# A change to a kernel

A Trainium2 kernel in raw Bass. Each change is traced through the code before it is run; then its result is given, and at the end why.

## The inputs

From the reference program:

~~~python
D_MODEL = 1024
BATCH = 1
SEQ = 256
DEPTH = 1
A_HEADS = 8
A_HEAD_DIM = 64
A_WIDTH = A_HEADS * A_HEAD_DIM
DILATED_PATTERNS = ((128, 1), (512, 4), (2048, 16))
BAND_BLOCK = 128
B_HEADS = 4
QK_NOPE_DIM = 128
QK_ROPE_DIM = 64
QK_HEAD_DIM = QK_NOPE_DIM + QK_ROPE_DIM
V_HEAD_DIM = 128
Q_LORA_RANK = 256
KV_LORA_RANK = 256
B_WIDTH = B_HEADS * V_HEAD_DIM
ROPE_THETA = 10000.0
Q_BLOCK = 128
MIX_WIDTH = A_WIDTH + B_WIDTH
IN_PROJ_WIDTH = 3 * A_WIDTH + Q_LORA_RANK + KV_LORA_RANK + QK_ROPE_DIM
NUM_BUCKETS = 32
MAX_DISTANCE = 2048
N_EXPERTS = 32
TOP_K = 4
D_FF = D_MODEL
SWIGLU_LIMIT = 7.0
SWIGLU_ALPHA = 1.702
EXPERT_BLOCK = 256
RMS_EPS = 1e-6
kernel_name = 'hybrid_dilated_mla_moe_block'
_drawn_inputs = setup_inputs
def setup_inputs(seed: int = 0) -> dict:
    key = jax.random.key(seed)
    ks = jax.random.split(key, 20)
    f32 = jnp.float32
    def nrm(k, shape, scale):
        return jax.random.normal(k, shape, f32) * scale
    def gain(k, shape):
        return 1.0 + 0.02 * jax.random.normal(k, shape, f32)
    L = DEPTH
    return {
        'x': nrm(ks[0], (BATCH, SEQ, D_MODEL), 1.0),
        'attn_norm_g': gain(ks[1], (L, D_MODEL)),
        'w_in': nrm(ks[2], (L, D_MODEL, IN_PROJ_WIDTH), D_MODEL ** -0.5),
        'a_q_norm_g': gain(ks[3], (L, A_HEAD_DIM)),
        'a_k_norm_g': gain(ks[4], (L, A_HEAD_DIM)),
        'rel_bias': nrm(ks[5], (NUM_BUCKETS, A_HEADS), 0.5),
        'q_a_norm_g': gain(ks[6], (L, Q_LORA_RANK)),
        'w_q_b': nrm(ks[7], (L, Q_LORA_RANK, B_HEADS * QK_HEAD_DIM), Q_LORA_RANK ** -0.5),
        'kv_a_norm_g': gain(ks[8], (L, KV_LORA_RANK)),
        'w_kv_b': nrm(ks[9], (L, KV_LORA_RANK, B_HEADS * (QK_NOPE_DIM + V_HEAD_DIM)), KV_LORA_RANK ** -0.5),
        'b_q_norm_g': gain(ks[10], (L, QK_HEAD_DIM)),
        'b_k_norm_g': gain(ks[11], (L, QK_HEAD_DIM)),
        'w_out': nrm(ks[12], (L, MIX_WIDTH, D_MODEL), MIX_WIDTH ** -0.5),
        'ffn_norm_g': gain(ks[13], (L, D_MODEL)),
        'router_w': nrm(ks[14], (L, D_MODEL, N_EXPERTS), D_MODEL ** -0.5),
        'router_b': nrm(ks[15], (L, N_EXPERTS), 0.01),
        'w_gate_up': nrm(ks[16], (L, N_EXPERTS, D_MODEL, 2 * D_FF), D_MODEL ** -0.5),
        'b_gate_up': nrm(ks[17], (L, N_EXPERTS, 2 * D_FF), 0.02),
        'w_down': nrm(ks[18], (L, N_EXPERTS, D_FF, D_MODEL), D_FF ** -0.5),
        'b_down': nrm(ks[19], (L, N_EXPERTS, D_MODEL), 0.02),
    }
def setup_inputs(seed=0):
    import zlib
    import numpy as np
    out = dict(_drawn_inputs(seed))
    spreads = {}
    factors = {'attn_norm_g': 3.108,
     'a_q_norm_g': 2.935,
     'a_k_norm_g': 6.662,
     'q_a_norm_g': 4.427,
     'b_q_norm_g': 3.984,
     'b_k_norm_g': 4.424,
     'b_gate_up': 5.194,
     'b_down': 21.341,
     'kv_a_norm_g': 3.209,
     'ffn_norm_g': 2.863,
     'router_b': 10.185}
    for name, (base, spread) in spreads.items():
        noise = np.random.default_rng([zlib.crc32(name.encode()), seed]).standard_normal(out[name].shape)
        drawn = base * np.exp(spread * noise) if base else spread * noise
        out[name] = jnp.asarray(drawn.astype(out[name].dtype))
    for name, factor in factors.items():
        out[name] = (out[name] * factor).astype(out[name].dtype)
    return out
~~~

## The kernel

This version passes the check below. Parts that the changes do not touch are left out, as marked.

~~~python
from contextlib import ExitStack
import numpy as np
import concourse.bass as bass
from concourse import mybir
F32 = mybir.dt.float32
BF16 = mybir.dt.bfloat16
I32 = mybir.dt.int32
ALU = mybir.AluOpType
ACT = mybir.ActivationFunctionType
AX = mybir.AxisListType.X
P = 128
SEQ, D = 256, 1024
TT = SEQ // P
KD = D // P
HALF = 512
# ... lines 16 to 22 left out
EXPERTS, TOP_K, FF = 32, 4, 1024
LIMIT, ALPHA = 7.0, 1.702
EPS = 1e-6
BUCKETS, MAX_DIST = 32, 2048
NEG = -1e30
LOW = -3e38
SLOT = 64
# ... lines 30 to 33 left out
NCHUNK, DCHUNK = 4, 2
def constants():
    eye = np.eye(P, dtype=np.float32)
    iota = np.tile(np.arange(1, 65, dtype=np.float32), (P, 1))
    before = np.triu(np.ones((P, P), np.float32), 1)
# ... lines 39 to 42 left out
    ang = np.arange(SEQ, dtype=np.float32)[:, None] * inv[None, :]
# ... lines 44 to 52 left out
    half = BUCKETS // 2
    log_b = half + (np.log(df / half) / np.float32(np.log(MAX_DIST / half)) * half).astype(np.int32)
    bucket = np.where(d < half, np.maximum(d, 0), np.minimum(log_b, BUCKETS - 1))
# ... lines 56 to 62 left out
class Steps:
    def __init__(self, sem, names):
        self.sem, self.names, self.next = sem, list(names), 0
        assert len(set(self.names)) == len(self.names)
    def at(self, name):
        return self.names.index(name) + 1
    def done(self, name, instruction):
        assert self.names[self.next] == name, (self.names[self.next], name)
        self.next += 1
        instruction.then_inc(self.sem, 1)
def layer_kernel(nc, x, attn_norm_g, w_in, a_q_norm_g, a_k_norm_g, rel_bias, q_a_norm_g, w_q_b, kv_a_norm_g,
                 w_kv_b, b_q_norm_g, b_k_norm_g, w_out, ffn_norm_g, router_w, router_b, w_gate_up, b_gate_up,
                 w_down, b_down, c_all, c_rel, out):
    with ExitStack() as ctx:
        def sb(name, shape, dt=F32):
            return ctx.enter_context(nc.sbuf_tensor(name, shape, dt))
        def sem(name):
            return ctx.enter_context(nc.semaphore(name))
        ring = sb("ring", [P, 2 * KD * 2 * FF])
        dring = sb("dring", [P, 2 * KD * D])
        GU = [ring[:, b * KD * 2 * FF:(b + 1) * KD * 2 * FF].rearrange("p (k n) -> p k n", k=KD) for b in range(2)]
        DN = [dring[:, b * KD * D:(b + 1) * KD * D].rearrange("p (k n) -> p k n", k=KD) for b in range(2)]
        late = dring[:, KD * D:]
        xs = late[:, 4096:6144].rearrange("p (t n) -> p t n", t=TT)
        hn = sb("hn", [P, TT, D])
        work = sb("work", [P, 4352])
        ident = sb("ident", [P, P])[:, :]
        iota = sb("iota", [P, 64])[:, :]
        eye3 = sb("eye3", [P, EXPERTS])[:, :]
        b_gu = sb("b_gu", [P, HALF])[:, :]
# ... lines 93 to 97 left out
        onehot = sb("onehot", [P, 2, SLOT])
# ... lines 99 to 108 left out
        GT, y_flat, xe_flat, sel_flat, selG_flat, hT, gu_flat = (wcut(n) for n in (256, 1024, 1024, 256, 256, 512, 1024))
        assert w0 == 4352
        y_sb = y_flat.rearrange("p (h n) -> p h n", h=2)
        xeT = xe_flat.rearrange("p (k j) -> p k j", k=KD)
        sel = sel_flat.rearrange("p (t j) -> p t j", t=TT)
        selG = selG_flat.rearrange("p (t j) -> p t j", t=TT)
        g_sb, u_sb = gu_flat[:, 0:512], gu_flat[:, 512:1024]
        sqw = work[:, 0:1280]
        zeros = y_flat[:, 0:HALF]
# ... lines 118 to 121 left out
        hT_last = xe_flat[:, 0:512]
        w_router = hT[:, 0:256].rearrange("p (k e) -> p k e", k=KD)
        k_rot = hT[:, 256:384].rearrange("p (t r) -> p t r", t=TT)
        gq_rope, gk_rope = hT[:, 384:448], hT[:, 448:512]
        causal = gu_flat[:, 0:256]
        cos2 = gu_flat[:, 256:384].rearrange("p (t r) -> p t r", t=TT)
        sin2 = gu_flat[:, 384:512].rearrange("p (t r) -> p t r", t=TT)
        before, ones = gu_flat[:, 640:768], gu_flat[:, 768:896]
        row_id, expert_id = gu_flat[:, 896:897], gu_flat[:, 897:897 + EXPERTS]
# ... lines 131 to 148 left out
        qTa = tcut(4 * SEQ).rearrange("p (h t) -> p h t", h=4)
        kTa = tcut(4 * SEQ).rearrange("p (h t) -> p h t", h=4)
        qTn = tcut(4 * SEQ).rearrange("p (h t) -> p h t", h=4)
        kTn = tcut(4 * SEQ).rearrange("p (h t) -> p h t", h=4)
        qTr = tcut(4 * SEQ)[:, 0:2 * SEQ].rearrange("p (h t) -> p h t", h=2)
        kTr = tcut(4 * SEQ)[:, 0:2 * SEQ].rearrange("p (h t) -> p h t", h=2)
        bias_a = tcut(A_HEADS * SEQ).rearrange("p (h t) -> p h t", h=A_HEADS)
# ... lines 156 to 170 left out
        mixT = [late[:, 6144 + t * D:6144 + (t + 1) * D].rearrange("p (k t) -> p k t", k=KD) for t in range(TT)]
# ... lines 172 to 203 left out
        rel_pos = [rcut(TT) for _ in range(2)]
        slot_gate = [rcut(TT) for _ in range(2)]
        R = gu_flat
# ... lines 207 to 217 left out
        PAIR = 2 * SLOT
        FINE = 3
        y_out = ring[:, 0:2 * D].rearrange("p (t n) -> p t n", t=TT)
        bank = [ctx.enter_context(nc.psum_tensor(f"bank{i}", [P, HALF], F32)) for i in range(8)]
# ... lines 222 to 238 left out
        place_of = {(t, h): (n, j) for n, (t, hs) in heads_of.items() for j, h in enumerate(hs)}
# ... lines 240 to 247 left out
        ps_gate, ps_up, ps_a, ps_b = (bank[(len(jobs) + n) % 8] for n in range(4, 8))
        jobs += [(n, "dve", n if n[:4] != "rank" else f"posr{n[4]}") for n in tail]
        tail_done = ("oP00", "oP10", "hT00", "oP01", "hT10", "hT01", "oP11a", "lg0", "oP11b", "rank0", "oP11", "hT11", "lg1", "rank1")
        job_at = {n: i for i, (n, _, _) in enumerate(jobs)}
        def bank_of(name):
            return bank[bank_at[job_at[name]]]
        gate_of, up_of, down_of = (ps_gate, ps_a), (ps_up, ps_b), (ps_up, ps_a)
        y_acc = [[bank_of(f"oP{t}{h}") for h in range(2)] for t in range(TT)]
        pe_steps, dve_steps, act_steps, pool_steps = sem("pe_steps"), sem("dve_steps"), sem("act_steps"), sem("pool_steps")
        def first_home(k):
            ps, k0 = (ps_gate, 0) if k < 2 else (ps_a, 2) if k < 6 else (ps_b, 6)
            return ps, (k - k0) * PAIR
        PE = Steps(pe_steps, list(first_done) + [n for n, _, _ in jobs[:-len(tail)] if n not in first_done] + list(tail_done) + ["cnt", "cum", "gateT", "table"])
# ... lines 261 to 270 left out
        DVE = Steps(dve_steps,
                    ["busy", "gA", "xT00", "xT01", "rx0", "rel", "xT10", "xT11", "rx1", "rc0", "gB", "ga", "gb", "cT0", "rc1", "cT1"]
                    + [f"{n}{t}" for t in range(2) for n in ("sumq", "rq", "sumk", "addk", "rk", "sumA", "rAq", "rAk", "nscale", "kpe", "kscale")]
                    + [f"{n}{t}" for t in range(2) for n in ("tnq", "taq")]
                    + [f"s0h{h}" for h in range(0, 4)] + ["max00"] + [f"s0h{h}" for h in range(4, 8)] + ["max01"]
                    + [f"s0h{h}" for h in range(8, 12)] + ["max02"]
# ... lines 277 to 289 left out
        POOL = Steps(pool_steps,
                     ["half", "px0", "px1"]
                     + [f"{n}{t}" for t in range(2) for n in ("pc", "gk", "kc", "ks1", "ks2", "kadd")]
                     + [f"{n}{t}" for t in range(2) for n in ("gq", "qc", "qs1", "qs2", "qadd", "pq", "pk", "pa")]
                     + ["n00", "n01", "n02", "n10", "n11", "zero_G", "p20", "p21", "zero_y"])
        ld = {n: sem("ld_" + n) for n in ("x0", "x0b", "x1", "g_attn", "gains", "ident", "const", "wCK0", "wCK1", "wCK2", "wCK3", "wCK4", "wCK6", "wQ", "wV", "lora", "rel", "small", "wout0", "wout1",
                                          "bias_a", "b_gu", "b_dn", "gain_pk")}
        st_rev, st_bias = sem("st_rev"), sem("st_bias")
        st_out = sem("st_out")
        gu_loaded = [[sem(f"gu_loaded{b}{c}") for c in range(NCHUNK)] for b in range(2)]
        dn_loaded = [sem(f"dn_loaded{b}") for b in range(2)]
        gu_last = [[sem(f"gu_last{b}{c}") for c in range(NCHUNK)] for b in range(2)]
        gu_used, dn_used = sem("gu_used"), sem("dn_used")
        select_steps, sel_ready, onehot_ready = sem("select_steps"), sem("sel_ready"), sem("onehot_ready")
        xet_done, xet_ready = sem("xet_done"), sem("xet_ready")
        xet_first_done, xet_first_ready = sem("xet_first_done"), sem("xet_first_ready")
        gu_first, gu_half = sem("gu_first"), sem("gu_half")
        gt_done, gt_ready = sem("gt_done"), sem("gt_ready")
        gate_ready, up_ready, upgate_ready = sem("gate_ready"), sem("up_ready"), sem("upgate_ready")
# ... lines 309 to 316 stand in the diff
            return t[:, c * (KD // NCHUNK):(c + n) * (KD // NCHUNK), :]
        def gu_dram(e, c, n=1):
            w = w_gate_up[e] if isinstance(e, int) else w_gate_up[bass.ds(e, 1)].rearrange("a d f -> (a d) f")
            return w.rearrange("(p k) f -> p k f", k=KD)[:, c * (KD // NCHUNK):(c + n) * (KD // NCHUNK), :]
        def dn_whole(e):
            w = w_down[e] if isinstance(e, int) else w_down[bass.ds(e, 1)].rearrange("a d f -> (a d) f")
            return w.rearrange("(p k) f -> p k f", p=P)
        def dn_dram(e, c):
            return dn_whole(e)[:, c * (KD // DCHUNK):(c + 1) * (KD // DCHUNK), :]
        def dn_fill(b, c):
            return DN[b][:, c * (KD // DCHUNK):(c + 1) * (KD // DCHUNK), :]
        SLABS = ((0, 1), (1, 1), (2, 1), (3, 1), (4, 2), (6, 2))
        block = ctx.enter_context(nc.Block())
        @block.sync
        def _(sp):
            w_rows = w_in[0].rearrange("(k p) n -> p k n", p=P)
            w_out_rows = w_out[0].rearrange("(k p) n -> p k n", p=P)
            sp.dma_start(xs[:, 0, 0:HALF], x[0, 0:P, 0:HALF]).then_inc(ld["x0"], 16)
            sp.dma_start(xs[:, 0, HALF:D], x[0, 0:P, HALF:D]).then_inc(ld["x0b"], 16)
            for k, n in SLABS:
                sp.dma_start(w_ce[:, k:k + n], w_rows[:, k:k + n, C_COL:IN_W]).then_inc(ld[f"wCK{k}"], 16)
                sp.dma_start(w_k[:, k:k + n], w_rows[:, k:k + n, 512:1024]).then_inc(ld[f"wCK{k}"], 16)
                if k == 4:
                    sp.dma_start(xs[:, 1, :], x[0, P:SEQ, :]).then_inc(ld["x1"], 16)
            sp.dma_start(iota, c_all[:, P:P + 64]).then_inc(ld["const"], 16)
            sp.dma_start(eye3, c_all[:, P + 64:C_SMALL]).then_inc(ld["const"], 16)
            sp.dma_start(gu_flat[:, 0:C_ALL_W - C_SMALL], c_all[:, C_SMALL:]).then_inc(ld["const"], 16)
# ... lines 344 to 347 left out
            for j in range(4):
                sp.dma_start(b_raw[j * EXPERTS:(j + 1) * EXPERTS, :], b_gate_up[0][:, j * HALF:(j + 1) * HALF]).then_inc(ld["b_gu"], 16)
            sp.dma_start(w_out_sb[0], w_out_rows[:, :, 0:HALF]).then_inc(ld["wout0"], 16)
            sp.dma_start(w_out_sb[1], w_out_rows[:, :, HALF:D]).then_inc(ld["wout1"], 16)
# ... lines 352 to 365 left out
            def first_down(b, c, k0, n):
                sp.dma_start(dn_fill(b, c)[:, k0:k0 + n, :], dn_dram(b, c)[:, k0:k0 + n, :]).then_inc(dn_loaded[b], 16)
# ... lines 368 to 390 left out
            def fetch_first():
# ... lines 392 to 400 left out
                for n in range(2 * DCHUNK):
                    b, c = n // DCHUNK, n % DCHUNK
                    sp.wait_ge(dn_used, n + 1)
                    sp.dma_start(dn_fill(b, c), dn_dram(e[b], c)).then_inc(dn_loaded[b], 16)
            def fetch(i, fine):
                e = [expert(i * 2 + (b + 2)) for b in range(2)]
                m = 1 if fine else 2
                for b in range(2):
                    for c in range(0, NCHUNK, m):
                        sp.wait_ge(gu_used, i * (2 * NCHUNK) + (b * NCHUNK + c + m))
                        sp.dma_start(fill(GU[b], c, m), gu_dram(e[b], c, m)).then_inc(gu_loaded[b][c - c % 2], 16)
                for b in range(2):
                    if fine:
                        for c in range(DCHUNK):
                            sp.wait_ge(dn_used, i * (2 * DCHUNK) + (b * DCHUNK + c + 1))
                            sp.dma_start(dn_fill(b, c), dn_dram(e[b], c)).then_inc(dn_loaded[b], 16)
                    else:
                        sp.wait_ge(dn_used, i * (2 * DCHUNK) + (b + 1) * DCHUNK)
                        sp.dma_start(DN[b], dn_whole(e[b])).then_inc(dn_loaded[b], 16)
            def fetch_last(i):
                e = [expert(i * 2 + (b + 2)) for b in range(2)]
                for b in range(2):
# ... lines 423 to 433 stand in the diff
            sp.wait_ge(dve_steps, DVE.at("main_e"))
            with sp.Fori(1, FINE) as i:
                fetch(i, True)
# ... lines 437 to 447 stand in the diff
            def begin(name):
                n = job_at[name]
                last_here = [m for m in range(n) if bank_at[m] == bank_at[n]][-1:]
                for m in last_here:
                    _, engine, step = jobs[m]
                    if engine == "dve":
                        pe.wait_ge(dve_steps, DVE.at(step))
                    else:
                        pe.wait_ge(act_steps, ACTS.at(step))
                return bank_of(name)
            def keep_busy(columns):
                nc.tensor.matmul(bank[7][:, 0:columns], zeros[:, 0:P], zeros[:, 0:columns], start=True, stop=True)
            pe.wait_ge(dve_steps, DVE.at("busy"))
            keep_busy(HALF)
            keep_busy(3 * P)
            pe.wait_ge(ld["ident"], 16)
            pe.wait_ge(ld["g_attn"], 16)
            b = begin("gA")
            PE.done("gA", nc.tensor.transpose(b[:, 0:8], gr_a, ident[0:8, 0:8]))
            def turn_in(t):
                pe.wait_ge(ld[f"x{t}"], 16)
                for g in range(2):
# ... lines 470 to 472 left out
                    for j in range(4):
                        last = nc.tensor.transpose(b[:, j * P:(j + 1) * P], xs[:, t, (4 * g + j) * P:(4 * g + j + 1) * P], ident)
# ... lines 475 to 480 left out
            def latent(t):
                pe.wait_ge(dve_steps, DVE.at(f"cT{t}"))
                for name, k0, w, n0, n in (("qba", 0, wqb, 0, 384), ("qbb", 0, wqb, 384, 384), ("kva", 2, wkvb, 0, 512), ("kvb", 2, wkvb, 512, 512)):
                    b = begin(f"{name}{t}")
                    for k in range(2):
                        last = nc.tensor.matmul(b[:, 0:n], cT[:, k0 + k, t * P:(t + 1) * P], w[:, k, n0:n0 + n], start=k == 0, stop=k == 1)
# ... lines 487 to 496 left out
            def turn_latent(t):
                b = begin(f"cT{t}")
                pe.wait_ge(act_steps, ACTS.at(f"pE{t}"))
                for j in range(4):
                    last = nc.tensor.transpose(b[:, j * P:(j + 1) * P], pr[:, t, C_COL + j * P:C_COL + (j + 1) * P], ident)
# ... lines 502 to 514 left out
            for k0, n in SLABS:
                slab(1, k0, n, banks)
                if k0 == 3:
                    pe.wait_ge(ld["gains"], 16 * GAIN_DMAS)
                    b = begin("gB")
                    PE.done("gB", nc.tensor.transpose(b[:, 0:16], gr, ident[0:16, 0:16]))
# ... lines 521 to 531 left out
            def turn(name, blocks):
                b = begin(name)
                for j, src in enumerate(blocks):
                    last = nc.tensor.transpose(b[:, j * P:(j + 1) * P], src, ident)
# ... lines 536 to 547 left out
            def scores(t, even, odd):
# ... lines 549 to 553 left out
                for pair in zip(*(heads_of[n][1] for n in (even, odd))):
                    outs = [banks[place_of[t, h][0]][:, place_of[t, h][1] * nk:(place_of[t, h][1] + 1) * nk] for h in pair]
                    if pair[0] < A_HEADS:
                        for n, h, o in zip((even, odd), pair, outs):
                            r = slice(64 * (h % 2), 64 * (h % 2) + 64)
                            last[n] = nc.tensor.matmul(o, qTa[r, h // 2, t * P:(t + 1) * P], kTa[r, h // 2, 0:nk], start=True, stop=True)
                    else:
                        for h, o in zip(pair, outs):
                            nc.tensor.matmul(o, qTn[:, h - A_HEADS, t * P:(t + 1) * P], kTn[:, h - A_HEADS, 0:nk], start=True, stop=False)
                        for n, h, o in zip((even, odd), pair, outs):
                            g = h - A_HEADS
                            r = slice(64 * (g % 2), 64 * (g % 2) + 64)
# ... lines 566 to 575 left out
            for g in range(3):
                pe.wait_ge(pool_steps, POOL.at(f"n0{g}"))
# ... lines 578 to 627 left out
            def turn_x(t, g):
                pe.wait_ge(dve_steps, DVE.at(f"oP{t}{g}"))
                turn(f"hT{t}{g}", [xs[:, t, (4 * g + j) * P:(4 * g + j + 1) * P] for j in range(4)])
            def logits(t, ks, b):
                for k in ks:
                    if k % 4 == 0:
                        pe.wait_ge(dve_steps, DVE.at(f"hT{t}{k // 4}"))
# ... lines 635 to 656 left out
            def gather(blocks):
                for k in blocks:
                    o = (ps_a if k < KD // 2 else ps_b)[:, (k % 4) * PAIR:(k % 4 + 1) * PAIR]
# ... lines 660 to 662 left out
            def gather_first(blocks, t):
                for k in blocks:
                    ps, at = first_home(k)
                    last = nc.tensor.matmul(ps[:, at:at + PAIR], hn[:, t, k * P:(k + 1) * P], sel[:, t, :], start=False, stop=t == TT - 1,
                                            skip_group_check=True)
# ... lines 668 to 679 left out
            nc.tensor.matmul(ps_gate[:, 2 * PAIR:4 * PAIR], ident, hn[:, 0, 0:SEQ], start=False, stop=True, skip_group_check=True)
# ... lines 681 to 684 left out
            def scatter():
                for t in range(TT):
                    for h in range(2):
                        nc.tensor.matmul(y_acc[t][h][:, :], GT[:, t * P:(t + 1) * P], y_sb[:, h, :],
                                         start=False, stop=False, skip_group_check=True)
            def add_bias(b):
                for u, ps in enumerate((gate_of[b], up_of[b])):
                    for h in range(2):
                        rows = slice((2 * u + h) * EXPERTS, (2 * u + h + 1) * EXPERTS)
                        nc.tensor.matmul(ps[64 * h:64 * h + 64, :], onehot[rows, b, :], b_gu[rows, :], start=False, stop=False,
                                         tile_position=(rows.start, 64 * h))
            def half_columns(w, h):
                return w.rearrange("p (q h c) -> p q h c", h=2, c=4)[:, :, h, :]
            def gate_up_rows(b, rows):
                for k in rows:
                    for u, ps in enumerate((gate_of[b], up_of[b])):
                        for h in range(2):
                            last = nc.tensor.matmul(ps[64 * h:64 * h + 64, :], xeT[:, k, b * SLOT:(b + 1) * SLOT],
# ... lines 703 to 727 left out
            def turn_hidden(n):
                pe.wait_ge(h_ready, n + 1)
                for c in range(4):
                    last = nc.tensor.transpose(ps_gate[:, c * P:(c + 1) * P], g_sb[:, c * P:(c + 1) * P], ident)
                last.then_inc(t_done, 1)
            def place_rows(i):
                pe.wait_ge(sel_ready, i * 2 + 1)
                pe.wait_ge(up_ready, i * 2 + 2)
                for t in range(TT):
                    last = nc.tensor.transpose(ps_b[:, t * P:(t + 1) * P], selG[:, t, :], ident)
                last.then_inc(gt_done, 1)
            def down(b):
                for c in range(DCHUNK):
                    for k in range(4):
                        o = k * P + c * SLOT
                        for h in range(2):
                            last = nc.tensor.matmul(down_of[b][64 * h:64 * h + 64, :], hT[:, o:o + SLOT], DN[b][:, c * 4 + k, h * HALF:(h + 1) * HALF],
                                                    start=c == 0 and k == 0, stop=c == DCHUNK - 1 and k == 3)
                    last.then_inc(dn_used, 1)
            def down_both(i, dn_count):
# ... lines 748 to 752 left out
                pe.wait_ge(sel_ready, i * 2 + 2)
# ... lines 754 to 760 left out
            def first_pair():
# ... lines 762 to 777 left out
                for t in range(TT):
                    last = nc.tensor.transpose(gate_ps[:, t * P:(t + 1) * P], gate[:, t, :], ident)
# ... lines 780 to 792 left out
                place_rows(0)
                down_both(0, 64)
            def pair_of_experts(i, fine):
# ... lines 796 to 806 left out
                place_rows(i)
                down_both(i, i * 32 + 64 if fine else (i + 7) * 16)
            cnt_ps, cum_ps, table_ps = ps_b[0:EXPERTS, 0:1], ps_b[0:EXPERTS, 8:9], ps_b[:, 64:64 + 3 * MORE]
            gate_ps = ps_a[0:EXPERTS, 0:SEQ]
            pe.wait_ge(act_steps, ACTS.at("b_gu"))
            def last_pair(i):
                gate_up_last(i, 0, range(0, 2))
                pe.wait_ge(onehot_ready, i * 2 + 1)
                add_bias(0)
                gate_up_last(i, 0, range(2, 4))
                pe.wait_ge(y_ready, i * 2 + 1)
                scatter()
                gate_up_last(i, 1, range(0, 2))
                pe.wait_ge(onehot_ready, i * 2 + 2)
                add_bias(1)
# ... lines 822 to 846 stand in the diff
            turns_less = pe.value_load(turns[0:1, 0:1], min_val=EXPERTS // 2 - 1, max_val=(EXPERTS + MAX_MORE) // 2 - 1)
            with pe.Fori(1, FINE + 1) as i:
                pair_of_experts(i, True)
# ... lines 850 to 864 stand in the diff
                act.wait_ge(act_steps, ACTS.at(name))
            act.dma_start(ident, c_all[:, 0:P]).then_inc(ld["ident"], 16)
            act.dma_start(gr_a, attn_norm_g[0].rearrange("(k p) -> k p", p=P)).then_inc(ld["g_attn"], 16)
            def square_x(t):
                act.wait_ge(ld[f"x{t}"], 16)
                if t == 0:
                    act.wait_ge(ld["x0b"], 16)
                ACTS.done(f"sqx{t}", nc.scalar.activation(sq[:, 0:D], xs[:, t, :], ACT.Square, scale=float(D) ** -0.5, accum_out=r_x[:, t:t + 1]))
                own(f"sqx{t}")
            square_x(0)
            act.dma_start(rel_tab, c_rel[:, :]).then_inc(ld["rel"], 16)
            act.dma_start(rel_sb, rel_bias[:, :]).then_inc(ld["rel"], 16)
            for at, g, n in ((0, ffn_norm_g, 8), (8, q_a_norm_g, 2), (10, kv_a_norm_g, 2)):
                act.dma_start(gr[at:at + n, :], g[0].rearrange("(k p) -> k p", p=P)).then_inc(ld["gains"], 16)
            for at, g in ((12, a_q_norm_g), (13, a_k_norm_g)):
# ... lines 880 to 889 left out
            def scaled(name, o, n, r):
                act.wait_ge(pe_steps, PE.at(name))
                ACTS.done(name, nc.scalar.activation(o, bank_of(name)[:, 0:n], ACT.Copy, scale=r))
# ... lines 893 to 911 left out
            act.dma_start(bias_a, bass.AP(dram_bias, P - 1, [[A_HEADS * 384 - 1, P], [384, A_HEADS], [1, SEQ]])).then_inc(ld["bias_a"], 16)
# ... lines 913 to 934 left out
            def copied(name, o, i):
                act.wait_ge(pe_steps, PE.at(name))
                ACTS.done(name, nc.scalar.activation(o, i, ACT.Copy))
# ... lines 938 to 940 left out
            for t in range(TT):
                cols = slice(t * P, (t + 1) * P)
                copied(f"tnk{t}", kTn[:, :, cols], of(f"tnk{t}"))
                copied(f"trq{t}", qTr[:, :, cols], of(f"trq{t}", 2))
                copied(f"trk{t}", kTr[:, :, cols], of(f"trk{t}", 2))
                copied(f"tak{t}", kTa[:, :, cols], of(f"tak{t}"))
# ... lines 947 to 953 left out
            for g in range(3):
                copied(f"P0{g}", probT0[:, g * 512:(g + 1) * 512], bank_of(f"P0{g}")[:, :])
            exponentials(1, range(8, 12))
            scaled("pV1", pr[:, 1, 1024:1536], 512, r_x[:, 1:2])
            copied("vA0", mixT[0][:, 0:4, :], of("vA0"))
            for g in range(0, 6, 2):
                copied(f"P1{g}", probT1[g], bank_of(f"P1{g}")[:, :])
            copied("vA1", mixT[1][:, 0:4, :], of("vA1"))
            act.wait_ge(ld["b_gu"], 64)
            for u in range(2):
                for h in range(2):
                    for part in range(2):
                        rows = slice((2 * u + h) * EXPERTS, (2 * u + h + 1) * EXPERTS)
                        raw = b_raw[(2 * u + part) * EXPERTS:(2 * u + part + 1) * EXPERTS, :].rearrange("p (q h c) -> p q h c", h=2, c=4)
                        last = nc.scalar.activation(b_gu[rows, part * 256:(part + 1) * 256].rearrange("p (q c) -> p q c", c=4),
                                                    raw[:, :, h, :], ACT.Copy)
            ACTS.done("b_gu", last)
            act.dma_start(ffn_gain_pk[:, :], ffn_norm_g[0].rearrange("(p k) -> p k", k=KD)).then_inc(ld["gain_pk"], 16)
            def square(t, g):
                act.wait_ge(dve_steps, DVE.at(f"oP{t}{g}"))
                half = slice(g * HALF, (g + 1) * HALF)
                ACTS.done(f"sq2_{t}{g}", nc.scalar.activation(hn[:, t, half], xs[:, t, half], ACT.Square, scale=float(D) ** -0.5,
                                                              accum_out=ss_2[:, t, g:g + 1]))
            def normalise(t):
                own(f"sq2_{t}1")
                act.wait_ge(pool_steps, POOL.at(f"p2{t}"))
                ACTS.done(f"hn{t}", nc.scalar.activation(hn[:, t, :].rearrange("p (k q) -> p k q", k=KD), xs[:, t, :].rearrange("p (q k) -> p k q", k=KD),
                                                         ACT.Copy, scale=r_2[:, t:t + 1]))
# ... lines 982 to 996 left out
            nc.scalar.activation(GT[0:EXPERTS, :], ps_a[0:EXPERTS, 0:SEQ], ACT.Copy).then_inc(y_ready, 1)
# ... lines 998 to 1000 left out
            def turned_hidden(n, o):
                act.wait_ge(t_done, n + 1)
                nc.scalar.activation(o, ps_gate[:, :], ACT.Copy).then_inc(hT_ready, 1)
            def rows_placed(i):
                act.wait_ge(gt_done, i + 1)
                nc.scalar.activation(GT, ps_b[:, 0:SEQ], ACT.Copy).then_inc(gt_ready, 1)
            def expert_rows(b, n):
                act.wait_ge(dn_used, (n + 1) * DCHUNK)
                for h in range(2):
                    last = nc.scalar.activation(y_sb[64 * b:64 * b + 64, h, :], down_of[b][64 * h:64 * h + 64, :], ACT.Copy)
                last.then_inc(y_ready, 1)
            def pair_of_experts(i):
                sigmoid(0, i * 2)
                turned_hidden(i * 2, hT)
                sigmoid(1, i * 2 + 1)
                rows_placed(i)
                expert_rows(0, i * 2)
                turned_hidden(i * 2 + 1, hT)
                expert_rows(1, i * 2 + 1)
            def last_pair(i):
                sigmoid(0, i * 2)
                turned_hidden(i * 2, hT)
                sigmoid(1, i * 2 + 1)
# ... lines 1024 to 1037 stand in the diff
            with act.Fori(1, turns_less) as i:
                pair_of_experts(i)
            last_pair(turns_less)
        @block.vector
        def _(dve):
            V = nc.vector
            def own(name):
                dve.wait_ge(dve_steps, DVE.at(name))
            def ps(name, rows=P):
                dve.wait_ge(pe_steps, PE.at(name))
                return bank_of(name)[0:rows, :]
            def mean(name, r, add, times):
                DVE.done(name, V.tensor_scalar(r, r, add, times, ALU.add, ALU.mult))
            def with_gain(name, o, at, n=4):
                src = ps(name)[:, 0:512].rearrange("p (k t) -> p k t", k=4)
                g = gains[:, at:at + 4].unsqueeze(2).to_broadcast([P, 4, P])
                DVE.done(name, V.tensor_tensor(o, src, g, ALU.mult))
            DVE.done("busy", V.memset(zeros, 0.0))
            DVE.done("gA", V.tensor_copy(gains[:, 0:8], ps("gA")[:, 0:8]))
# ... lines 1057 to 1070 left out
            DVE.done("rel", V.tensor_tensor(rel_rev, ps("rel", A_HEADS)[:, 0:384], rel_tab[0:A_HEADS, 384:768], ALU.add))
# ... lines 1072 to 1074 left out
            DVE.done("gB", V.tensor_copy(gains[:, 8:24], ps("gB")[:, 0:16]))
# ... lines 1076 to 1107 left out
            for t in range(TT):
                cols = slice(t * P, (t + 1) * P)
                DVE.done(f"tnq{t}", V.tensor_scalar(qTn[:, :, cols], ps(f"tnq{t}").rearrange("p (h t) -> p h t", h=4), gain_b, None, ALU.mult))
                DVE.done(f"taq{t}", V.tensor_scalar(qTa[:, :, cols], ps(f"taq{t}").rearrange("p (h t) -> p h t", h=4), gain_a, None, ALU.mult))
            dve.wait_ge(ld["const"], 48)
            def masked(t, m):
                nk = (t + 1) * P
                for h in range(4 * m, 4 * m + 4):
                    n, j = place_of[t, h]
                    r = r_a[:, t, h:h + 1] if h < 8 else r_q[:, t, h - 8:h - 7]
                    add = bias_a[:, h, SEQ - nk:SEQ] if h < 8 else causal[:, SEQ - nk:SEQ]
                    DVE.done(f"s{t}h{h}", V.scalar_tensor_tensor(prob[t][:, h, :], ps(n)[:, j * nk:(j + 1) * nk], r, add, ALU.mult, ALU.add))
# ... lines 1120 to 1124 left out
            def weighted(g):
                p = prob[1][:, 2 * g:2 * g + 2, :]
                DVE.done(f"n1{g}", V.tensor_tensor(p, p, den[:, 1, 2 * g:2 * g + 2].unsqueeze(2).to_broadcast([P, 2, SEQ]), ALU.mult))
            def mixed(t):
                DVE.done(f"vB{t}", V.tensor_copy(mixT[t][:, 4:8, :], ps(f"vB{t}").rearrange("p (h t) -> p h t", h=4)))
# ... lines 1130 to 1145 left out
            for g in range(1, 6, 2):
                DVE.done(f"P1{g}", V.tensor_copy(probT1[g], ps(f"P1{g}")))
            mixed(1)
            def residual(t, g):
                part = xs[:, t, g * HALF:(g + 1) * HALF]
                DVE.done(f"oP{t}{g}", V.tensor_tensor(part, ps(f"oP{t}{g}"), part, ALU.add))
            def seed(t, g):
                own(f"oP{t}{g}")
                DVE.done(f"y_seed{t}{g}", V.tensor_copy(y_acc[t][g][:, :], xs[:, t, g * HALF:(g + 1) * HALF]))
# ... lines 1155 to 1157 left out
            def h2(t, g):
                with_gain(f"hT{t}{g}", h2T[t][:, 4 * g:4 * g + 4, :], 8 + 4 * g)
            def logits(t):
                src = ps(f"lg{t}")
# ... lines 1162 to 1174 left out
            def take_tokens():
                for k0, ps, n in ((0, ps_a, 1), (4, ps_b, 2)):
                    yield n
                    V.tensor_tensor(xeT[:, k0:k0 + 4, :], ps[:, :].rearrange("p (k j) -> p k j", k=4),
                                    ffn_gain_pk[:, k0:k0 + 4].unsqueeze(2).to_broadcast([P, 4, PAIR]), ALU.mult).then_inc(xet_ready, 1)
            def place(t):
                src = ps(f"rank{t}")
                DVE.done(f"posr{t}", V.scalar_tensor_tensor(pos[:, t, :], src[:, 0:EXPERTS], 1.0, mask[:, t, :], ALU.add, ALU.mult))
                own(f"posr{t}")
                for b in range(2):
                    last = V.tensor_scalar(sel[:, t, b * SLOT:(b + 1) * SLOT], iota, pos[:, t, b:b + 1], None, ALU.is_equal)
# ... lines 1186 to 1196 left out
            for n, b in enumerate((ps_a, ps_b)):
# ... lines 1198 to 1216 left out
            def first_tokens(k0, n, done):
                ps, o = first_home(k0)
                V.tensor_tensor(xeT[:, k0:k0 + n, :], ps[:, o:o + n * PAIR].rearrange("p (k j) -> p k j", k=n),
# ... lines 1220 to 1228 left out
            DVE.done("cnt", V.tensor_copy(cnt[0:E], ps_b[0:E, 0:1]))
            own("cnt")
            DVE.done("x1", V.tensor_scalar(extra[0:E], cnt[0:E], float(SLOT), None, ALU.is_gt))
            own("x1")
            DVE.done("x2", V.scalar_tensor_tensor(extra[0:E], cnt[0:E], 2.0 * SLOT, extra[0:E], ALU.is_gt, ALU.add))
            own("x2")
            DVE.done("x3", V.scalar_tensor_tensor(extra[0:E], cnt[0:E], 3.0 * SLOT, extra[0:E], ALU.is_gt, ALU.add))
# ... lines 1236 to 1245 left out
            DVE.done("cum", V.tensor_copy(cum[0:E], ps_b[0:E, 8:9]))
# ... lines 1247 to 1256 left out
            for t in range(TT):
                for b in range(2):
                    last = V.tensor_scalar(selG[:, t, b * SLOT:(b + 1) * SLOT], iota, pos[:, t, b:b + 1], gate[:, t, b:b + 1],
                                           ALU.is_equal, ALU.mult)
            last.then_inc(sel_ready, 1)
            dve.wait_ge(pe_steps, PE.at("table"))
            DVE.done("table", V.tensor_copy(table, ps_b[:, 64:64 + 3 * MORE]))
# ... lines 1264 to 1270 left out
            DVE.done("first_m", V.tensor_scalar(slot_first[:, EXPERTS:SLOTS], table[:, 0:MORE], -8.0 * SLOT, 8.0 * SLOT, ALU.mult, ALU.add))
            own("first_m")
            DVE.done("first", V.scalar_tensor_tensor(slot_first[:, EXPERTS:SLOTS], table[:, MORE:2 * MORE], float(SLOT), slot_first[:, EXPERTS:SLOTS], ALU.mult, ALU.add))
            def select():
                for t in range(TT):
                    for b in range(2):
                        last = V.tensor_scalar(sel[:, t, b * SLOT:(b + 1) * SLOT], iota, rel_pos[b][:, t:t + 1], None, ALU.is_equal)
                last.then_inc(sel_ready, 1)
                for t in range(TT):
                    for b in range(2):
                        last = V.tensor_scalar(selG[:, t, b * SLOT:(b + 1) * SLOT], iota, rel_pos[b][:, t:t + 1], slot_gate[b][:, t:t + 1],
                                               ALU.is_equal, ALU.mult)
                last.then_inc(sel_ready, 1)
            def hidden(b, n):
                dve.wait_ge(gu_used, (n + 1) * NCHUNK)
                V.tensor_scalar(g_sb, gate_of[b][:, :], LIMIT, None, ALU.min).then_inc(gate_ready, 1)
                V.tensor_scalar(u_sb, up_of[b][:, :], LIMIT, -LIMIT, ALU.min, ALU.max).then_inc(up_ready, 1)
                dve.wait_ge(gate_ready, n + 1)
                dve.wait_ge(up_ready, n + 1)
                V.scalar_tensor_tensor(u_sb, u_sb, 1.0, g_sb, ALU.add, ALU.mult).then_inc(upgate_ready, 1)
                dve.wait_ge(upgate_ready, n + 1)
                dve.wait_ge(sig_ready, n + 1)
                V.tensor_tensor(g_sb.rearrange("p (c q) -> p c q", c=4), gate_of[b][:, :].rearrange("p (q c) -> p c q", c=4),
                                u_sb.rearrange("p (q c) -> p c q", c=4), ALU.mult).then_inc(h_ready, 1)
            def pair_of_experts(i):
                for b in range(2):
                    hidden(b, i * 2 + b)
                dve.wait_ge(select_steps, (i + 1) * SEL_OPS)
                dve.wait_ge(gt_done, i + 1)
                select()
                for m in take_tokens():
                    dve.wait_ge(xet_done, (i + 1) * 2 + m)
            own("first")
            pair_of_experts(0)
            turns_less = dve.value_load(turns[0:1, 0:1], min_val=EXPERTS // 2 - 1, max_val=(EXPERTS + MAX_MORE) // 2 - 1)
            with dve.Fori(1, turns_less) as i:
                pair_of_experts(i)
# ... lines 1308 to 1321 stand in the diff
            def own(name):
                pool.wait_ge(pool_steps, POOL.at(name))
            def rotate(kind, t, o, scratch, cos, sin):
                POOL.done(f"{kind}c{t}", G.tensor_tensor(scratch[0], o, cos, ALU.mult))
                POOL.done(f"{kind}s1{t}", G.tensor_tensor(scratch[1][..., 0:32], o[..., 32:64], sin[..., 0:32], ALU.mult))
                POOL.done(f"{kind}s2{t}", G.tensor_tensor(scratch[1][..., 32:64], o[..., 0:32], sin[..., 32:64], ALU.mult))
                own(f"{kind}s2{t}")
                return G.tensor_tensor(o, scratch[0], scratch[1], ALU.add)
            def root(name, r, n, made):
                pool.wait_ge(dve_steps, DVE.at(made))
                POOL.done(name, G.tensor_tensor(r, r, minus_half[:, :].to_broadcast([P, n]), ALU.pow))
            POOL.done("half", G.memset(minus_half[:, :], -0.5))
            own("half")
            for t in range(TT):
                root(f"px{t}", r_x[:, t:t + 1], 1, f"rx{t}")
            pool.wait_ge(ld["const"], 48)
# ... lines 1338 to 1359 left out
            for b in range(2):
                G.tensor_copy(onehot[:, b, :], eye3[:, b:b + 1].to_broadcast([P, SLOT])).then_inc(onehot_ready, 1)
# ... lines 1362 to 1364 left out
            for g in range(3):
                weighted(f"n0{g}", prob[0][:, 4 * g:4 * g + 4, :], den[:, 0, 4 * g:4 * g + 4], [P, 4, P], "rden0")
            for g in range(2):
                weighted(f"n1{g}", prob[1][:, 2 * g:2 * g + 2, :], den[:, 1, 2 * g:2 * g + 2], [P, 2, SEQ], "rden10")
            pool.wait_ge(pe_steps, PE.at("vB1"))
            POOL.done("zero_G", G.memset(GT, 0.0))
# ... lines 1371 to 1384 left out
            def pair_of_experts(i):
                for b in range(2):
                    select(b, i * 2 + (b + 2))
                for b in range(2):
                    e = slot_expert(i * 2 + (b + 2))
                    pool.wait_ge(gu_used, i * (2 * NCHUNK) + (b + 1) * NCHUNK)
                    G.tensor_copy(onehot[:, b, :], eye3[:, bass.ds(e, 1)].to_broadcast([P, SLOT])).then_inc(onehot_ready, 1)
# ... lines 1392 to 1394 left out
            with pool.Fori(1, turns_less) as i:
                pool.wait_ge(sel_ready, i * 2 + 1)
# ... lines 1397 to 1399 left out
def kernel(**inputs):
# ... lines 1401 to 1411 left out
    args.append(nc.dram_tensor("out_0_dram", (1, SEQ, D), _mybir.dt.float32, kind="ExternalOutput").ap())
    for i, name in enumerate(_INS):
# ... lines 1414 to 1418 left out
~~~

## The check

Each version is built for the chip and then run in the instruction-level simulator with its race detector on. The run must end, and the outputs must be finite and agree with the reference within bounds. A version can fail by a data race, a semaphore race, a deadlock, NaN or inf, wrong values, a read of memory that it has not written, or a refusal by the build. The simulator fills memory that was never written with NaN and refuses most reads of bytes that still belong to an earlier tile.

## Change 1, to the kernel above

~~~diff
--- before.py
+++ after.py
@@ -309,8 +309,11 @@
         sig_ready, h_ready = sem("sig_ready"), sem("h_ready")
         t_done, hT_ready = sem("t_done"), sem("hT_ready")
         y_ready, y_final, out_ready = sem("y_ready"), sem("y_final"), sem("out_ready")
-        dn_last, y_last0, y_last1, out_dve = sem("dn_last"), sem("y_last0"), sem("y_last1"), sem("out_dve")
-        LAST_DOWN = tuple((0, r, 2) for r in range(0, KD, 2)) + ((1, 0, 2), (1, 2, 2)) + tuple((1, r, 1) for r in range(4, KD))
+        dn_last, y_act, y_dve, out_dve = sem("dn_last"), sem("y_act"), sem("y_dve"), sem("out_dve")
+        LAST_DOWN = tuple((0, r, None) for r in range(0, KD, 2)) + ((1, 0, None),) + tuple((1, r, h) for h in range(2) for r in range(2, KD, 2))
+        QUARTER = HALF // 2
+        y_end = gu_flat.rearrange("p (h n) -> p h n", h=2)
+        end_bank = (ps_a, ps_b)
         dn_last_loaded = [sem(f"dn_last_loaded{n}") for n in range(len(LAST_DOWN))]
         SEL_OPS = 4
         def fill(t, c, n=1):
@@ -423,11 +426,13 @@
                     for c in range(NCHUNK):
                         sp.wait_ge(gu_used, i * (2 * NCHUNK) + (b * NCHUNK + c + 1))
                         sp.dma_start(fill(GU[b], c), gu_dram(e[b], c)).then_inc(gu_last[b][c], 16)
-                for n, (b, r, rows) in enumerate(LAST_DOWN):
-                    c, k = r // 4, r % 4
-                    if k == 0:
-                        sp.wait_ge(dn_used, i * (2 * DCHUNK) + b * DCHUNK + c + 1)
-                    sp.dma_start(dn_fill(b, c)[:, k:k + rows, :], dn_dram(e[b], c)[:, k:k + rows, :]).then_inc(dn_last_loaded[n], 16)
+                for n, (b, r, h) in enumerate(LAST_DOWN):
+                    cols = slice(0, D) if h is None else slice(h * HALF, (h + 1) * HALF)
+                    if r % 4 == 0:
+                        sp.wait_ge(dn_used, i * (2 * DCHUNK) + b * DCHUNK + r // 4 + 1)
+                    elif (b, r, h) == (1, 2, 1):
+                        sp.wait_ge(dn_used, i * (2 * DCHUNK) + 2 * DCHUNK)
+                    sp.dma_start(DN[b][:, r:r + 2, cols], dn_whole(e[b])[:, r:r + 2, cols]).then_inc(dn_last_loaded[n], 16)
             fetch_first()
             sp.wait_ge(dve_steps, DVE.at("turns_less"))
             turns_fetch = sp.value_load(turns[0:1, 1:2], min_val=EXPERTS // 2 - 2, max_val=(EXPERTS + MAX_MORE) // 2 - 2)
@@ -437,11 +442,11 @@
             with sp.Fori(FINE, turns_fetch) as i:
                 fetch(i, False)
             fetch_last(turns_fetch)
+            sp.wait_ge(out_ready, 1)
+            sp.dma_start(out[0, 0:P, 0:HALF], y_out[:, 0, 0:HALF]).then_inc(st_out, 16)
             for h in range(2):
-                for t in range(TT):
-                    sp.wait_ge(out_dve if h == 0 else out_ready, t + 1)
-                    half = slice(h * HALF, (h + 1) * HALF)
-                    sp.dma_start(out[0, t * P:(t + 1) * P, half], y_out[:, t, half]).then_inc(st_out, 16)
+                sp.wait_ge(out_dve, 1 + h)
+                sp.dma_start(out[0, P:SEQ, h * HALF:(h + 1) * HALF], y_out[:, 1, h * HALF:(h + 1) * HALF]).then_inc(st_out, 16)
             sp.wait_ge(st_out, 16 * 2 * TT)
         @block.tensor
         def _(pe):
@@ -822,25 +827,66 @@
                 turn_hidden(i * 2)
                 gate_up_last(i, 1, range(2, 4))
                 pe.wait_ge(hT_ready, i * 2 + 1)
-                down_last(0, range(0, 6), ps_up, hT)
+                down_last(range(0, 6))
                 turn_hidden(i * 2 + 1)
-                place_rows(i)
-                down_last(0, range(6, 8), ps_up, hT)
+                place_last(i)
+                down_last(range(6, 8))
                 pe.wait_ge(gt_ready, i + 1)
                 pe.wait_ge(hT_ready, i * 2 + 2)
-                down_last(1, range(0, 8), ps_b, hT_last)
-            def down_last(b, rows, ps, h_sb):
+                for h in range(2):
+                    down_end(0, h)
+                    down_end(1, h)
+                pe.wait_ge(y_act, 1)
+                pe.wait_ge(y_dve, 1)
+                for h in range(2):
+                    add_rows(0, y_sb, h, slice(0, HALF), False)
+                for r in range(2, KD):
+                    down_end(r, 0)
+                for r in range(2, 6):
+                    down_end(r, 1)
+                add_last(0)
+                for r in range(6, KD):
+                    down_end(r, 1)
+                add_last(1)
+            def add_last(h):
+                pe.wait_ge(y_act, 2 + h)
+                add_rows(1, y_end, h, slice(0, QUARTER), True)
+                pe.wait_ge(y_dve, 2 + h)
+                add_rows(1, y_end, h, slice(QUARTER, HALF), True).then_inc(y_final, 1)
+            def last_piece(b, r, h):
+                pe.wait_ge(dn_last_loaded[LAST_DOWN.index((b, r, h))], 16)
+            def down_last(rows):
                 for r in rows:
-                    c, k = r // 4, r % 4
-                    for n, (piece_b, piece_r, _) in enumerate(LAST_DOWN):
-                        if (piece_b, piece_r) == (b, r):
-                            pe.wait_ge(dn_last_loaded[n], 16)
-                    o = k * P + c * SLOT
+                    if r % 2 == 0:
+                        last_piece(0, r, None)
+                    o = (r % 4) * P + (r // 4) * SLOT
                     for h in range(2):
-                        last = nc.tensor.matmul(ps[64 * h:64 * h + 64, :], h_sb[:, o:o + SLOT], DN[b][:, r, h * HALF:(h + 1) * HALF],
+                        last = nc.tensor.matmul(ps_up[64 * h:64 * h + 64, :], hT[:, o:o + SLOT], DN[0][:, r, h * HALF:(h + 1) * HALF],
                                                 start=r == 0, stop=r == KD - 1)
                 if rows[-1] == KD - 1:
                     last.then_inc(dn_last, 1)
+            def down_end(r, h):
+                if r % 2 == 0:
+                    last_piece(1, r, h if r >= 2 else None)
+                o = (r % 4) * P + (r // 4) * SLOT
+                for q in range(2):
+                    n0 = h * HALF + q * QUARTER
+                    last = nc.tensor.matmul(end_bank[h][64 * q:64 * q + 64, 0:QUARTER], hT_last[:, o:o + SLOT], DN[1][:, r, n0:n0 + QUARTER],
+                                            start=r == 0, stop=r == KD - 1)
+                if r == KD - 1:
+                    last.then_inc(dn_last, 1)
+            def place_last(i):
+                pe.wait_ge(sel_ready, i * 2 + 1)
+                pe.wait_ge(up_ready, i * 2 + 2)
+                for b in range(2):
+                    for t in range(TT):
+                        last = nc.tensor.matmul(ps_b[64 * t:64 * t + 64, b * P:(b + 1) * P], selG[:, t, b * SLOT:(b + 1) * SLOT], ident, start=True, stop=True)
+                last.then_inc(gt_done, 1)
+            def add_rows(b, y, h, cols, stop):
+                for t in range(TT):
+                    last = nc.tensor.matmul(y_acc[t][h][:, cols], GT[64 * t:64 * t + 64, b * P:(b + 1) * P], y[64 * t:64 * t + 64, h, cols],
+                                            start=False, stop=stop, skip_group_check=True)
+                return last
             first_pair()
             pe.wait_ge(gu_half, 16 * NCHUNK)
             pe.wait_ge(dve_steps, DVE.at("turns_less"))
@@ -850,15 +896,6 @@
             with pe.Fori(FINE + 1, turns_less) as i:
                 pair_of_experts(i, False)
             last_pair(turns_less)
-            for h, copied in ((0, y_last0), (1, y_last1)):
-                for q in range(2):
-                    pe.wait_ge(copied, 2 + q)
-                    cols = slice(q * 256, (q + 1) * 256)
-                    for t in range(TT):
-                        last = nc.tensor.matmul(y_acc[t][h][:, cols], GT[:, t * P:(t + 1) * P], y_sb[:, h, cols],
-                                                start=False, stop=True, skip_group_check=True)
-                        if q == 1:
-                            last.then_inc(y_final, 1)
         @block.scalar
         def _(act):
             def own(name):
@@ -1024,14 +1061,18 @@
                 turned_hidden(i * 2 + 1, hT_last)
                 rows_placed(i)
                 act.wait_ge(dn_last, 1)
-                nc.scalar.activation(y_sb[0:64, 0, :], ps_up[0:64, :], ACT.Copy).then_inc(y_last0, 1)
-                act.wait_ge(dn_last, 2)
-                for q in range(2):
-                    cols = slice(q * 256, (q + 1) * 256)
-                    nc.scalar.activation(y_sb[64:128, 0, cols], ps_b[0:64, cols], ACT.Copy).then_inc(y_last0, 1)
-                for t in range(TT):
-                    act.wait_ge(y_final, TT + t + 1)
-                    nc.scalar.activation(y_out[:, t, HALF:D], y_acc[t][1][:, :], ACT.Copy).then_inc(out_ready, 1)
+                for c in range(2):
+                    last = nc.scalar.activation(y_sb[64 * c:64 * c + 64, 0, :], ps_up[0:64, :], ACT.Copy)
+                last.then_inc(y_act, 1)
+                for h in range(2):
+                    act.wait_ge(dn_last, 2 + h)
+                    for c in range(2):
+                        last = nc.scalar.activation(y_end[64 * c:64 * c + 64, h, 0:QUARTER], end_bank[h][0:64, 0:QUARTER], ACT.Copy)
+                    last.then_inc(y_act, 1)
+                    act.wait_ge(y_final, 1 + h)
+                    nc.scalar.activation(y_out[:, 0, h * HALF:(h + 1) * HALF], y_acc[0][h][:, :], ACT.Copy).then_inc(out_ready, 1)
+                act.wait_ge(out_ready, 2)
+                act.dma_start(out[0, 0:P, HALF:D], y_out[:, 0, HALF:D]).then_inc(st_out, 16)
             pair_of_experts(0)
             act.wait_ge(dve_steps, DVE.at("turns_less"))
             turns_less = act.value_load(turns[0:1, 0:1], min_val=EXPERTS // 2 - 1, max_val=(EXPERTS + MAX_MORE) // 2 - 1)
@@ -1308,14 +1349,16 @@
             for b in range(2):
                 hidden(b, turns_less * 2 + b)
             dve.wait_ge(dn_last, 1)
-            V.tensor_copy(y_sb[0:64, 1, :], ps_up[64:128, :]).then_inc(y_last1, 1)
-            dve.wait_ge(dn_last, 2)
-            for q in range(2):
-                cols = slice(q * 256, (q + 1) * 256)
-                V.tensor_copy(y_sb[64:128, 1, cols], ps_b[64:128, cols]).then_inc(y_last1, 1)
-            for t in range(TT):
-                dve.wait_ge(y_final, t + 1)
-                V.tensor_copy(y_out[:, t, 0:HALF], y_acc[t][0][:, :]).then_inc(out_dve, 1)
+            for c in range(2):
+                last = V.tensor_copy(y_sb[64 * c:64 * c + 64, 1, :], ps_up[64:128, :])
+            last.then_inc(y_dve, 1)
+            for h in range(2):
+                dve.wait_ge(dn_last, 2 + h)
+                for c in range(2):
+                    last = V.tensor_copy(y_end[64 * c:64 * c + 64, h, QUARTER:HALF], end_bank[h][64:128, 0:QUARTER])
+                last.then_inc(y_dve, 1)
+                dve.wait_ge(y_final, 1 + h)
+                V.tensor_copy(y_out[:, 1, h * HALF:(h + 1) * HALF], y_acc[1][h][:, :]).then_inc(out_dve, 1)
         @block.gpsimd
         def _(pool):
             G = nc.gpsimd
~~~

### Trace

1. The hunks, in order.
- Semaphores `y_last0`, `y_last1` become `y_act`, `y_dve`. `LAST_DOWN` goes from 10 to 11 entries. `QUARTER` is 256. `y_end` is a view of `gu_flat` (g_sb and u_sb). `end_bank` is `(ps_a, ps_b)`.
- `fetch_last`: down pieces are two rows each; expert 1's rows 2 to 7 are split by column half.
- Output stores: SP issues three, ACT one, all on `st_out`.
- PE `last_pair`: `place_last`, `down_last`, `down_end`, `add_rows`, `add_last` replace `place_rows` and the removed tail loop.
- ACT and DVE tails: duplicated copies into `y_sb` and `y_end`; ACT writes token block 0 of `y_out`, DVE block 1.

2. Does each new DMA piece wait for its old readers? In `fetch_last(i)` the four b=0 entries wait at r=0 for `dn_used` >= 4i+1 and at r=4 for 4i+2. `(1,0,None)` waits for 4i+3; `(1,2,0)` follows on the same queue and stays in chunk 0. `(1,4,0)` waits for 4i+2+1+1 = 4i+4. `(1,2,1)` waits for 4i+4, stronger than needed, and `(1,4,1)` the same. `down` increments `dn_used` once per chunk, four per pair, and fetch i refills what pair i has read. Coverage is complete: b=0 rows 0 to 7; b=1 rows 0 and 1 whole, then rows 2 to 7 in both halves.

3. Does PE wait for each piece by the right index? `down_last` calls `last_piece(0, r, None)` at even r. `down_end` calls `last_piece(1, 0, None)` for r=0 and `(1, r, h)` for r=2,4,6. All tuples exist, so `index` does not raise. Each semaphore receives one DMA's 16, so a wait of 16 means the whole piece. Odd rows follow their even row in the same half.

4. Is the GT layout consistent? `place_last` computes selG[:, t, b*64:b*64+64].T @ ident, a 64x128 block, into `ps_b[64t:64t+64, b*128:(b+1)*128]`. Four blocks fill 128 partitions by 256 columns, exactly what `rows_placed` copies. `add_rows(b, ...)` takes `GT[64t.., b*P..]` as lhsT (K=64 slots, M=128 tokens) and `y[64t.., h, cols]` as rhs. Operands share start partition 64t, and y must be present in both halves: the `for c in range(2)` copies do that. The sum over slots for b=0 and then b=1 equals the former 128-row contraction.

5. May `ps_b` be overwritten by `place_last`? It is `up_of[1]`; `pe.wait_ge(up_ready, i * 2 + 2)` follows DVE's read of it. selG is guarded by `sel_ready` >= 2i+1: pair 0 gives 1 and each `select` two more, selG last among the pair's inputs, so 3 at i=1. Repeated `start=True` in one quadrant clears only bits, as the Trainium skill's PSUM page says, and nothing accumulates there. Then `down_end(0, 1)` rewrites `ps_b` after `gt_ready` >= i+1, set by ACT's copy.

6. Is `ps_a` free for `down_end(0, 0)`? It is `gate_of[1]`, last read by the DVE multiply that increments `h_ready`; `turn_hidden(i * 2 + 1)` waits for that before PE reaches `down_end`. `hT_last` is guarded by `hT_ready` >= 2i+2.

7. Can `y_end` overwrite live g_sb or u_sb? ACT and DVE write it only after `dn_last` >= 2, incremented by `down_end(7, 0)`. PE's transposes of g_sb come earlier in its stream, and matmuls complete in program order per the TensorE page. DVE's own accesses precede `h_ready`. This closes.

8. Is `y_sb` free and complete? Writes wait for `dn_last` >= 1, after `scatter()` on PE. ACT fills h=0 for both halves, DVE fills h=1 for both. PE waits for `y_act` >= 1 and `y_dve` >= 1 before `add_rows(0, y_sb, ...)`. Each increment is on the second copy of an engine whose queue the skill calls strict FIFO.

9. Trace of the counters. `dn_last`: `down_last(range(6, 8))` gives 1, `down_end(7, 0)` 2, `down_end(7, 1)` 3. ACT: y_act 1, wait 2, y_act 2, wait `y_final` 1, copy, wait 3, y_act 3, wait `y_final` 2. DVE follows the same pattern. PE: `add_last(0)` needs y_act 2 and y_dve 2, which need only dn_last 2, already issued; it gives y_final 1. Rows 6 and 7 of half 1 follow, then `add_last(1)` with counts 3. `place_last` needs no ACT step that waits for a later PE instruction. No cycle appears.

10. Bank conflicts? ACT reads partitions 0:64 of `ps_up`, `ps_a` and `ps_b` while DVE reads 64:128: different quadrants, which the PSUM page allows. While `ps_a` is read, PE writes `ps_b` and later `y_acc`. Row tile 0 writes only `y_acc[0][h]`, row tile 64 only `y_acc[1][h]`, so two row tiles never share a bank. After y_final 1, ACT reads y_acc[0][0] and DVE y_acc[1][0], while PE goes on to `ps_b` and the h=1 banks. That the y_acc banks differ from the other four rests on unprinted job lists the diff leaves alone.

11. Accumulation: each `down_end` group has `start` at r=0 and `stop` at r=7, on its own 64 partitions (q) and bank (h). Interleaving groups are on other banks. The q=0 and q=1 groups share a bank but not quadrants, so neither `first_mm` clears the other. Output columns 0:256 and y_end columns 0:QUARTER and QUARTER:HALF match n0 = h*512+q*256. `y_acc` is never started, so the seed survives.

12. Stores. `y_out` lies in GU[0] row 0, whose PE readers precede `y_final`. SP waits for out_ready 1, then out_dve 1 and 2; ACT waits for out_ready 2 before its own DMA. `st_out` totals 4 x 16 = 64 = 16*2*TT. Every output quarter is stored once.

13. Legality: row starts 0 and 64 and column starts 0 and 64 are tile positions the TensorE page permits; fp32 PSUM reads go through ACT and DVE only. One more semaphore is small against the 256 on the core, of which some are reserved.

14. Weighing: no fault was met. The riskiest access is the new write of `y_end` over g_sb and u_sb, closed by the `dn_last` >= 2 wait behind `turn_hidden`; next is the row-tiled `add_rows`, closed by separate banks per t. The forecast is a pass, with the remaining doubt in unprinted lines.

Verdict before the run: it passes the check (chance of passing: 86 in 100).

### Result

The version passed the check. It also gave the right result on a Trainium2 chip.

## Why change 1 passed

A near version failed with a data race:

~~~text
PsumBankConflict: PSUM bank conflict (core 0): Activation READ(bank4) and the earlier DVE READ(bank4) both use PSUM bank 4, partitions 0-31, and nothing orders them: the earlier instruction is DVE instruction #438 and engine Activation is only synchronized with DVE instructions through #437.
Prior Instruction I-2588 : DVE TensorCopy wait:S[dn_last]>=2 out=[dt.float32@work_set+281856:[[4352, 64], [1, 256]]] in=[dt.float32@bank4_set:[[512, 64], [1, 256]]]  update:S[y_dve]++1
[cut]
~~~

From that version to this one (the hunks that bear on the fault; 2 others are left out):

~~~diff
--- before.py
+++ after.py
@@ -1068,15 +1067,10 @@
                 for h in range(2):
                     act.wait_ge(dn_last, 2 + h)
-                    for q in range(2):
-                        nc.scalar.activation(y_end[0:64, h, q * QUARTER:(q + 1) * QUARTER], end_bank[h][64 * q:64 * q + 64, 0:QUARTER],
-                                             ACT.Copy).then_inc(y_act, 1)
-                    if h == 0:
-                        act.wait_ge(y_final, 2)
-                        nc.scalar.activation(y_out[:, 0, 0:HALF], y_acc[0][0][:, :], ACT.Copy).then_inc(out_ready, 1)
-                for q in range(2):
-                    cols = slice(q * QUARTER, (q + 1) * QUARTER)
-                    act.wait_ge(y_final, 3 + q)
-                    nc.scalar.activation(y_out[:, 0, HALF:D][:, cols], y_acc[0][1][:, cols], ACT.Copy).then_inc(out_ready, 1)
-                act.wait_ge(out_ready, 3)
+                    for c in range(2):
+                        last = nc.scalar.activation(y_end[64 * c:64 * c + 64, h, 0:QUARTER], end_bank[h][0:64, 0:QUARTER], ACT.Copy)
+                    last.then_inc(y_act, 1)
+                    act.wait_ge(y_final, 1 + h)
+                    nc.scalar.activation(y_out[:, 0, h * HALF:(h + 1) * HALF], y_acc[0][h][:, :], ACT.Copy).then_inc(out_ready, 1)
+                act.wait_ge(out_ready, 2)
                 act.dma_start(out[0, 0:P, HALF:D], y_out[:, 0, HALF:D]).then_inc(st_out, 16)
             pair_of_experts(0)
@@ -1361,13 +1355,9 @@
             for h in range(2):
                 dve.wait_ge(dn_last, 2 + h)
-                for q in range(2):
-                    V.tensor_copy(y_end[64:128, h, q * QUARTER:(q + 1) * QUARTER], end_bank[h][64 * q:64 * q + 64, 0:QUARTER]).then_inc(y_dve, 1)
-                if h == 0:
-                    dve.wait_ge(y_final, 2)
-                    V.tensor_copy(y_out[:, 1, 0:HALF], y_acc[1][0][:, :]).then_inc(out_dve, 1)
-            for q in range(2):
-                cols = slice(q * QUARTER, (q + 1) * QUARTER)
-                dve.wait_ge(y_final, 3 + q)
-                V.tensor_copy(y_out[:, 1, HALF:D][:, cols], y_acc[1][1][:, cols]).then_inc(out_dve, 1)
+                for c in range(2):
+                    last = V.tensor_copy(y_end[64 * c:64 * c + 64, h, QUARTER:HALF], end_bank[h][64:128, 0:QUARTER])
+                last.then_inc(y_dve, 1)
+                dve.wait_ge(y_final, 1 + h)
+                V.tensor_copy(y_out[:, 1, h * HALF:(h + 1) * HALF], y_acc[1][h][:, :]).then_inc(out_dve, 1)
         @block.gpsimd
         def _(pool):
~~~

The easiest place to break is the final drain of `end_bank[h]`. ACT and DVE both wait for `dn_last` at `2 + h` and then read the same bank, and no semaphore orders one against the other.

The partition split keeps it right. ACT copies `end_bank[h][0:64, 0:QUARTER]` twice and DVE copies `end_bank[h][64:128, 0:QUARTER]` twice, so the two engines stay in different quadrants. The second copy supplies the duplicate rows that `add_rows` needs at start partition `64 * t`. ACT writes columns `0:QUARTER` of `y_end` and DVE writes `QUARTER:HALF`, so their outputs are disjoint too.

The near version split the work by destination instead. Both engines looped over q and read `end_bank[h][64 * q:64 * q + 64, 0:QUARTER]`. At q=0 both read partitions 0 to 63. The message names an Activation read of bank 4 against DVE instruction #438, waiting on `dn_last` >= 2, partitions 0-31, with Activation synchronized only through #437. That is the h=0, q=0 pair.

The rule is in the message, and the Trainium skill's PSUM page agrees: two engines may share a bank at one time only in different quadrants, and even a ScalarE read with a VectorE read raises `PSUM_COLLISION`. The near version on a chip: not run. In the earlier passing kernel the same drain was split as `ps_b[0:64, cols]` and `ps_b[64:128, cols]`.

The trace in hindsight. The forecast was right. Step 10 decided it, by the 0:64 and 64:128 reads.

One statement is too broad and one is false. Step 10, "two row tiles never share a bank": true of `add_rows`, but `add_bias` sends row tiles 0 and 32 into one bank, at partitions 0-63 and 64-127, so different quadrants. Step 11, "`y_acc` is never started, so the seed survives": by the PSUM page, a matmul without `first_mm` adds only where the written bit is set. The seed survives because an earlier matmul left those bits set, likely the `oP` matmuls whose code is left out.

Step 10 also rested on left-out job lists for `y_acc` using banks apart from the other four; the simulator run reported no conflict there, and the chip run gave the right result.

To carry over. When a change lets ScalarE and VectorE drain one PSUM bank after the same semaphore, check that the source partitions of the two engines fall in different 32-partition quadrants; disjoint destinations do not help.
